# A change to a kernel

A Trainium2 kernel in raw Bass. Each change is traced through the code before it is run; then its result is given, and at the end why.

## The inputs

From the reference program:

~~~python
D_MODEL = 2048
BATCH = 1
SEQ = 256
DEPTH = 2
MEM_LEN = 256
N_MIXERS = 2
HEAD_DIM = 128
MIX_WIDTH = D_MODEL
CROSS_HEADS = 4
CROSS_WIDTH = CROSS_HEADS * HEAD_DIM
TOK_WIDTH = MIX_WIDTH - CROSS_WIDTH
CONV_WIDTH = 3
DIFF_HEAD_DIM = 64
DIFF_HEADS = TOK_WIDTH // (2 * DIFF_HEAD_DIM)
IN_WIDTH = 3 * TOK_WIDTH + CROSS_WIDTH + MIX_WIDTH
ROPE_THETA = 10000.0
RMS_EPS = 1e-6
Q_BLOCK = 128
NEG_BIG = -1e30
N_CONV_LAYERS = (DEPTH + 1) // 2
N_DIFF_LAYERS = DEPTH // 2
kernel_name = "hybrid_shortconv_diffattn_memxattn"
_drawn_inputs = setup_inputs
def setup_inputs(seed: int = 0) -> dict:
    key = jax.random.key(seed)
    ks = jax.random.split(key, 14)
    f32 = jnp.float32
    x = jax.random.normal(ks[0], (BATCH, SEQ, D_MODEL), f32)
    mem = jax.random.normal(ks[1], (BATCH, MEM_LEN, D_MODEL), f32)
    offsets = jax.random.randint(ks[2], (BATCH, 1), 0, 1024, dtype=jnp.int32)
    positions = offsets + jnp.arange(SEQ, dtype=jnp.int32)[None, :]
    pre_norm = 1.0 + 0.05 * jax.random.normal(ks[3], (DEPTH, D_MODEL), f32)
    post_norm = 1.0 + 0.05 * jax.random.normal(ks[4], (DEPTH, D_MODEL), f32)
    mem_norm = 1.0 + 0.05 * jax.random.normal(ks[5], (DEPTH, D_MODEL), f32)
    w_in = jax.random.normal(ks[6], (DEPTH, D_MODEL, IN_WIDTH), f32) * D_MODEL ** -0.5
    w_kv_mem = jax.random.normal(ks[7], (DEPTH, D_MODEL, 2 * CROSS_WIDTH), f32) * D_MODEL ** -0.5
    w_out = jax.random.normal(ks[8], (DEPTH, MIX_WIDTH, D_MODEL), f32) * MIX_WIDTH ** -0.5
    conv_w = jax.random.normal(ks[9], (N_CONV_LAYERS, TOK_WIDTH, CONV_WIDTH), f32) * CONV_WIDTH ** -0.5
    diff_lambda = 0.1 * jax.random.normal(ks[10], (N_DIFF_LAYERS, 4, DIFF_HEAD_DIM), f32)
    diff_subln = 1.0 + 0.05 * jax.random.normal(ks[11], (N_DIFF_LAYERS, 2 * DIFF_HEAD_DIM), f32)
    return {"x": x, "mem": mem, "positions": positions, "pre_norm": pre_norm,
            "post_norm": post_norm, "mem_norm": mem_norm, "w_in": w_in,
            "w_kv_mem": w_kv_mem, "w_out": w_out, "conv_w": conv_w,
            "diff_lambda": diff_lambda, "diff_subln": diff_subln}
def setup_inputs(seed=0):
    import zlib
    import numpy as np
    out = dict(_drawn_inputs(seed))
    spreads = {}
    factors = {'mem_norm': 8.0, 'diff_lambda': 4.473, 'diff_subln': 8.0}
    for name, (base, spread) in spreads.items():
        noise = np.random.default_rng([zlib.crc32(name.encode()), seed]).standard_normal(out[name].shape)
        drawn = base * np.exp(spread * noise) if base else spread * noise
        out[name] = __import__('jax').numpy.asarray(drawn.astype(out[name].dtype))
    for name, factor in factors.items():
        out[name] = (out[name] * factor).astype(out[name].dtype)
    return out
~~~

## The kernel

This version passes the check below. Parts that the changes do not touch are left out, as marked.

~~~python
import math
import numpy as np
import concourse.bass as bass
from concourse import mybir
D_MODEL, SEQ, MEM_LEN, DEPTH = 2048, 256, 256, 2
HEAD_DIM, CROSS_HEADS, DIFF_DIM, CONV_WIDTH = 128, 4, 64, 3
CROSS_WIDTH = CROSS_HEADS * HEAD_DIM
TOK_WIDTH = D_MODEL - CROSS_WIDTH
ROPE_THETA, RMS_EPS, NEG_BIG = 10000.0, 1e-6, -1e30
P = 128
KT = D_MODEL // P
TT = SEQ // P
BCOLS = 256
ACOLS = 512
UNIT = 1024
SLOTS = 4
B_UNITS = KT * BCOLS // UNIT
A_UNITS = KT * ACOLS // UNIT
B_KT = KT // B_UNITS
K_KT = UNIT // CROSS_WIDTH
A_KT = KT // A_UNITS
PAIRS = TOK_WIDTH // BCOLS
QM_COL = 3 * TOK_WIDTH
GATE_COL = QM_COL + CROSS_WIDTH
XGATE_COL = GATE_COL + TOK_WIDTH
OUT_ORDER = [0, 2, 4, 6, 8, 12, 14, 10]
STORES = [(0, 0, 1024), (0, 1024, 2048)] + [(1, ACOLS * g, ACOLS * (g + 1)) for g in range(4)]
LAMBDA_INIT = 0.8 - 0.6 * math.exp(-0.3 * 1)
TWO_PI = (6.28125, 2029 / 2 ** 20, 2 * math.pi - 6.28125 - 2029 / 2 ** 20)
ROUND = 1.5 * 2.0 ** 23
PI_BELOW = 3.1415925
# ... lines 32 to 35 left out
G_MIX, U_MIX = 7, 32
# ... lines 37 to 40 left out
G_V, U_V = 40, 184
G_PAIR, U_PAIR = 43, 208
G_XG1, U_XG1 = 61, 280
G_OUT1, U_OUT1 = 63, 288
UNITS = U_OUT1 + 4 * A_UNITS
STEPS = KT // 2
N_MEM0, N_X, N_H1 = 0, STEPS, 2 * STEPS
def columns_before(G, row_groups):
    return G - row_groups
class Steps:
    def __init__(self, eng, sem, base=0):
        self.eng, self.sem, self.base, self.n = eng, sem, base, 0
    def did(self, ins):
        ins.then_inc(self.sem, 1)
        self.n += 1
    def need(self):
        if isinstance(self.base, int) and self.base + self.n == 0:
            return
        self.eng.wait_ge(self.sem, self.base + self.n)
def build(nc, x_in, mem_in, positions, pre_norm, post_norm, mem_norm, w_in, w_kv_mem, w_out,
          conv_w, diff_lambda, diff_subln, rope_consts, out):
    f32, f32r, i32 = mybir.dt.float32, mybir.dt.float32r, mybir.dt.int32
    ALU, ACT, AX = mybir.AluOpType, mybir.ActivationFunctionType, mybir.AxisListType.X
    def sb(name, shape, dt=f32):
        return nc.alloc_sbuf_tensor(name, shape, dt).ap()
    XA = sb("hT_split", [P, KT, 2 * SEQ], f32r)
    xc_at = -(-nc.sbuf_base // 32) * 32
    XC = sb("branchT_split", [P, KT, 2 * SEQ], f32r)
    memT = nc.alloc_sbuf_tensor_at("memT_plain", [P, KT, MEM_LEN], f32, offset=xc_at).ap()
    xb_at = -(-nc.sbuf_base // 32) * 32
    XB = sb("memT_split", [P, KT, 2 * MEM_LEN], f32r)
    L1 = nc.alloc_sbuf_tensor_at("layer1_area", [P, KT * 2 * MEM_LEN], f32, offset=xb_at).ap()
    xres = sb("x_residual", [P, TT, D_MODEL])
    S = sb("stage_area", [P, 2 * D_MODEL])
    raw = sb("raw_ring", [P, SLOTS, UNIT])
    whi = sb("hi_ring", [P, SLOTS, UNIT], f32r)
    wlo = sb("lo_ring", [P, SLOTS, UNIT], f32r)
# ... lines 78 to 88 left out
    gT = sb("normT", [P, 2 * DEPTH * KT])
# ... lines 90 to 93 left out
    V = S[:, 0:TT * TOK_WIDTH].rearrange("p (t d) -> p t d", t=TT)
# ... lines 95 to 99 left out
    def l1(at):
        return L1[:, at:at + 512]
# ... lines 102 to 129 left out
    y_root, y_part, y_half, root_begun = cols[:, 86:88], cols[:, 88:90], cols[:, 90:92], cols[:, 92:93]
    ps = nc.alloc_psum_tensor("psum", [P, 8, 512], f32).ap()
    def banks(s):
        return ps[:, 2 * s:2 * s + 2, :]
    score = ps[:, 4:8, :].rearrange("p (m b) c -> p m b c", b=2)
    score1 = score[:, :, 0, :].rearrange("p m (h k) -> p m h k", h=2)
    score0 = score[:, :, 1, 0:256].rearrange("p m (h k) -> p m h k", h=2)
    def sem(name):
        return nc.alloc_semaphore(name)
    raw_loaded = [sem(f"raw_loaded{i}") for i in range(SLOTS)]
    hi_ready, lo_ready = sem("hi_ready"), sem("lo_ready")
    unit_done, half_done = sem("unit_done"), sem("half_done")
    small_copied = sem("small_copied")
    bank_free = sem("bank_free")
    mem_loaded = [sem(f"mem_loaded{i}") for i in range(STEPS)]
    x_loaded, misc_loaded = [sem(f"x_loaded{i}") for i in range(TT)], sem("misc_loaded")
    x_again = sem("x_loaded_again")
    mem_rows_loaded, pre_rows_loaded = sem("mem_norm_loaded"), sem("pre_norm_loaded")
    unit_begun, hi_begun, lo_begun = sem("first_unit_half"), sem("first_hi_half"), sem("first_lo_half")
    keys_half, tile_turned = sem("first_keys_half_done"), sem("first_tile_turned")
    gpost_loaded, out_stored = sem("gpost_loaded"), sem("out_stored")
    qrot_loaded, krot_loaded = sem("qrot_loaded"), sem("krot_loaded")
    late_loaded = sem("positions_lambda_loaded")
    mem_squared, x_squared, x_new = sem("mem_squared"), sem("x_squared"), sem("x_new")
    y_squared, y_taken = sem("y_squared"), sem("y_taken")
    ident_step, const_ready = sem("ident_step"), sem("const_ready")
    tr_done, tr_hi, tr_lo = sem("tr_done"), sem("tr_hi"), sem("tr_lo")
    kept_even, kept_odd = sem("mem_kept_even"), sem("mem_kept_odd")
    mem1_hi, mem1_lo = sem("mem1_hi"), sem("mem1_lo")
    norm_turned, norm_ready = sem("norm_turned"), sem("norm_ready")
    diag_ready, row_done, row_copied = sem("diag_ready"), sem("row_done"), sem("row_copied")
    xs_ready = sem("xs_ready")
    angle_ready, table_ready = sem("angle_ready"), sem("table_ready")
    km_ready = sem("km_ready")
    xs_done, xmax_ready, xexp_done, xprob_ready = (sem("xscore_done"), sem("xmax_ready"),
                                                   sem("xexp_done"), sem("xprob_ready"))
    xt_done, xpt_ready, xo_done, xo_taken = sem("xturn_done"), sem("xprobT_ready"), sem("xout_done"), sem("xout_taken")
    tanh_done, branch_ready = sem("tanh_done"), sem("branch_ready")
# ... lines 168 to 173 left out
    X_SCALE, D_SCALE = HEAD_DIM ** -0.5, DIFF_DIM ** -0.5
# ... lines 175 to 177 left out
    def _(sp):
        def unit(u, slot, dst, src):
            if not isinstance(u, int) or u >= SLOTS:
                sp.wait_ge(lo_ready, u - SLOTS + 1)
            sp.dma_start(dst, src).then_inc(raw_loaded[slot], 16)
        def column_group(u, w, col, at={}):
            w = w.rearrange("(k p) n -> p k n", p=P)
            for n in range(B_UNITS):
                if n in at:
                    at[n]()
                unit(u + n, n % SLOTS, raw[:, n % SLOTS, :].rearrange("p (k c) -> p k c", k=B_KT),
                     w[:, B_KT * n:B_KT * (n + 1), bass.ds(col, BCOLS)])
        def row_group(u, w, col, order):
            w = w.rearrange("(k p) n -> p k n", p=P)
            for n, k in enumerate(order):
                unit(u + n, n % SLOTS, raw[:, n % SLOTS, :].rearrange("p (k c) -> p k c", k=A_KT),
                     w[:, k:k + A_KT, col:col + ACOLS])
        in_order = list(range(0, KT, A_KT))
        mem_v = mem_in[0].rearrange("(t p) d -> p t d", p=P)
        x_v = x_in[0].rearrange("(t p) d -> p t d", p=P)
        def load_mem(i):
            part = slice(2 * P * i, 2 * P * (i + 1))
            sp.dma_start(mem_raw[:, :, part], mem_v[:, :, part]).then_inc(mem_loaded[i], 16)
        def load_x(t):
            sp.dma_start(xres[:, t, :], x_v[:, t, :]).then_inc(x_loaded[t], 16)
        def load_rest():
            sp.dma_start(cols[:, 0:2], rope_consts).then_inc(misc_loaded, 16)
            sp.dma_start(subg_raw, diff_subln[0].rearrange("(p a) -> p a", a=1)).then_inc(misc_loaded, 16)
            sp.dma_start(convw.rearrange("p (t k) -> p t k", k=CONV_WIDTH),
                         conv_w[0].rearrange("(t p) k -> p t k", p=P)).then_inc(misc_loaded, 16)
        def first_keys(w):
            w = w.rearrange("(k p) n -> p k n", p=P)[:, :, 0:CROSS_WIDTH]
            load_mem(0)
            sp.dma_start(raw[:, 0, 0:CROSS_WIDTH], w[:, 0, :]).then_inc(unit_begun, 16)
            sp.dma_start(raw[:, 0, CROSS_WIDTH:], w[:, 1, :]).then_inc(raw_loaded[0], 16)
            for n in range(1, STEPS):
                load_mem(n)
                unit(n, n % SLOTS, raw[:, n % SLOTS, :].rearrange("p (k c) -> p k c", k=K_KT),
                     w[:, K_KT * n:K_KT * (n + 1), :])
                if n in (5, 6):
                    load_x(n - 5)
        def memory(l, u):
            if l == 0:
                first_keys(w_kv_mem[0])
                load_rest()
            else:
                for i in range(2):
                    column_group(u + B_UNITS * i, w_kv_mem[l], BCOLS * i)
            row_group(u + 2 * B_UNITS, w_kv_mem[l], CROSS_WIDTH, in_order)
        memory(0, U_KM0)
        for i in range(2):
            column_group(U_QM0 + B_UNITS * i, w_in[0], QM_COL + BCOLS * i)
        for i in range(2):
            column_group(U_XG0 + B_UNITS * i, w_in[0], XGATE_COL + BCOLS * i)
        with sp.Fori(0, PAIRS) as j:
            for g, col in enumerate((0, 2 * TOK_WIDTH, TOK_WIDTH, GATE_COL)):
                column_group(j * (4 * B_UNITS) + (U_MIX + B_UNITS * g), w_in[0], j * BCOLS + col)
        for g in range(4):
            row_group(U_OUT0 + A_UNITS * g, w_out[0], ACOLS * g, OUT_ORDER)
# ... lines 237 to 241 left out
        def swap_halves(G, src, dst, loaded):
            sp.wait_ge(bank_free, G + 1)
            for b in range(4):
                o = 32 * (b ^ 1)
                sp.dma_start(dst[32 * b:32 * b + 32, :], src[o:o + 32, :]).then_inc(loaded, 16)
        def pair(p, first=False):
            for g, col in enumerate((0, TOK_WIDTH, GATE_COL)):
                column_group(p * (3 * B_UNITS) + (U_PAIR + B_UNITS * g), w_in[1], p * BCOLS + col)
                if g == 0 and not first:
                    swap_halves(p * 3 + (G_PAIR - 2), kT, krot, krot_loaded)
            swap_halves(p * 3 + G_PAIR, qT, qrot, qrot_loaded)
# ... lines 253 to 260 left out
        for n, (t, lo_col, hi_col) in enumerate(STORES):
            sp.wait_ge(out_ready, n + 1)
            sp.dma_start(out[0, P * t:P * (t + 1), lo_col:hi_col], xres[:, t, lo_col:hi_col]).then_inc(out_stored, 16)
        sp.wait_ge(out_stored, 16 * len(STORES))
    @block.gpsimd
    def _(pool):
        nc.gpsimd.memset(ident, 0.0).then_inc(ident_step, 1)
        nc.gpsimd.memset(mask, 0.0).then_inc(ident_step, 1)
        nc.gpsimd.memset(ones, 1.0).then_inc(const_ready, 1)
        pool.wait_ge(ident_step, 2)
        nc.gpsimd.affine_select(out=ident, in_=ident, compare_op=ALU.not_equal, fill=1.0, base=0,
                                pattern=[[-1, P]], channel_multiplier=1).then_inc(const_ready, 1)
        nc.gpsimd.affine_select(out=mask, in_=mask, compare_op=ALU.is_ge, fill=NEG_BIG, base=0,
                                pattern=[[-1, P]], channel_multiplier=1).then_inc(const_ready, 1)
    @block.tensor
    def _(pe):
        mm = nc.tensor.matmul
        def first_bank_wait(G):
            if not isinstance(G, int) or G >= 2:
                pe.wait_ge(bank_free, G - 1)
        def column_group(G, u, s, X, x_steps=None, at={}):
            first_bank_wait(G)
            for n in range(B_UNITS):
                if n in at:
                    at[n]()
                if x_steps is not None:
                    pe.wait_ge(tr_lo, x_steps + 2 * (n + 1))
                pe.wait_ge(lo_ready, u + n + 1)
                hi = whi[:, n % SLOTS, :].rearrange("p (k c) -> p k c", k=B_KT)
                lo = wlo[:, n % SLOTS, :].rearrange("p (k c) -> p k c", k=B_KT)
                for k in range(B_KT):
                    kt = B_KT * n + k
                    for c in range(2):
                        o = banks(s)[:, c, :]
                        mm(o, hi[:, k, P * c:P * (c + 1)], X[:, kt, :], start=kt == 0, stop=False)
                        last = mm(o[:, SEQ:], lo[:, k, P * c:P * (c + 1)], X[:, kt, 0:SEQ],
                                  start=False, stop=kt == KT - 1)
                last.then_inc(unit_done, 1)
        def first_keys(X):
            def k_tile(n, k, tiles):
                kt = K_KT * n + k
                at = slice(CROSS_WIDTH * k, CROSS_WIDTH * (k + 1))
                hi, lo = whi[:, n % SLOTS, at], wlo[:, n % SLOTS, at]
                for c in tiles:
                    mm(ps[:, c, :], hi[:, P * c:P * (c + 1)], X[:, kt, :], start=kt == 0, stop=False)
                    last = mm(ps[:, c, SEQ:], lo[:, P * c:P * (c + 1)], X[:, kt, 0:SEQ], start=False, stop=kt == KT - 1)
                return last
            pe.wait_ge(tile_turned, 1)
            pe.wait_ge(lo_begun, 1)
            k_tile(0, 0, range(4))
            mem_turn(1)
            pe.wait_ge(tr_lo, N_MEM0 + 1)
            pe.wait_ge(lo_ready, 1)
            k_tile(0, 1, range(4)).then_inc(unit_done, 1)
            for n in range(1, STEPS - 1):
                mem_turn(n + 1)
                pe.wait_ge(tr_lo, N_MEM0 + n + 1)
                pe.wait_ge(lo_ready, n + 1)
                for k in range(K_KT):
                    last = k_tile(n, k, range(4))
                last.then_inc(unit_done, 1)
            pe.wait_ge(tr_lo, N_MEM0 + STEPS)
            pe.wait_ge(lo_ready, STEPS)
            for tiles, done in (((0, 1), keys_half), ((2, 3), unit_done)):
                for k in range(K_KT):
                    last = k_tile(STEPS - 1, k, tiles)
                last.then_inc(done, 1)
        def row_group(G, u, s, X, order, before=None, at={}, half_first=False):
            first_bank_wait(G)
            steps = [(n, (0, 1)) for n in range(A_UNITS)]
            if half_first:
                steps = steps[:-SLOTS] + [(n, (t,)) for t in range(TT) for n in range(A_UNITS - SLOTS, A_UNITS)]
            for n, tiles in steps:
                if 0 in tiles:
                    if n in at:
                        at[n]()
                    if before:
                        before(n)
                    pe.wait_ge(lo_ready, u + n + 1)
                hi = whi[:, n % SLOTS, :].rearrange("p (k c) -> p k c", k=A_KT)
                lo = wlo[:, n % SLOTS, :].rearrange("p (k c) -> p k c", k=A_KT)
# ... lines 342 to 351 left out
                if 1 in tiles:
                    last.then_inc(unit_done, 1)
                elif n == A_UNITS - 1:
                    last.then_inc(half_done, 1)
        def turn(n, src, ready=None):
            if n >= 4:
                pe.wait_ge(tr_lo, n - 3)
                if n < 4 + STEPS:
                    pe.wait_ge(kept_odd if n % 2 else kept_even, (n - 4) // 2 + 1)
            if ready:
                ready()
            for k in range(2):
                kt = 2 * (n % STEPS) + k
                for t in range(TT):
                    last = nc.tensor.transpose(ps[:, 4 + n % 4, 256 * k + P * t:256 * k + P * (t + 1)],
                                               src[:, t, P * kt:P * (kt + 1)], ident)
            last.then_inc(tr_done, 1)
        def cross_scores(l):
            pe.wait_ge(km_ready, l + 1)
            for h in range(CROSS_HEADS):
                for t in range(TT):
                    last = mm(ps[:, 4 + h, 256 * t:256 * (t + 1)], qmT[:, h, P * t:P * (t + 1)],
                              kmT[:, h, :], start=True, stop=True)
            last.then_inc(xs_done, 1)
        def cross_turn(l):
            pe.wait_ge(xprob_ready, l + 1)
            for h in range(CROSS_HEADS):
                for m in range(MEM_LEN // P):
                    for t in range(TT):
                        last = nc.tensor.transpose(ps[:, 4 + h, 256 * m + P * t:256 * m + P * (t + 1)],
                                                   xprob[l][:, 2 * h + t, P * m:P * (m + 1)], ident)
                last.then_inc(xt_done, 1)
        def cross_values(l):
            pe.wait_ge(xpt_ready, 4 * (l + 1))
            for h in range(CROSS_HEADS):
                for m in range(MEM_LEN // P):
                    last = mm(ps[:, 4 + h // 2, 256 * (h % 2):256 * (h % 2) + 256],
                              vm[:, m, P * h:P * (h + 1)], xprobT[l][:, h, 256 * m:256 * (m + 1)],
                              start=m == 0, stop=m == 1)
            last.then_inc(xo_done, 1)
        in_order = list(range(0, KT, A_KT))
        pe.wait_ge(const_ready, 3)
        def idle_turns(n):
            for _ in range(n):
                nc.tensor.transpose(ps[:, 6, 0:P], ident, ident)
        idle_turns(10)
        pe.wait_ge(mem_rows_loaded, 16)
        nc.tensor.transpose(ps[:, 7, 0:32], mem_rows, ident[0:32, 0:32]).then_inc(norm_turned, 1)
        def mem_turn(n):
            pe.wait_ge(mem_loaded[n], 16)
            if n == 3:
                pe.wait_ge(norm_ready, 1)
            turn(N_MEM0 + n, mem_raw)
        def turns_of(first, steps, src, ready=None):
            def run():
                if ready:
                    ready()
                for n in steps:
                    turn(first + n, src)
            return run
# ... lines 412 to 414 left out
        def rows_turn():
            pe.wait_ge(diag_ready, 2)
            pe.wait_ge(tr_lo, STEPS)
            pe.wait_ge(pre_rows_loaded, 16)
            nc.tensor.transpose(ps[:, 7, 256:288], pre_rows, ident[0:32, 0:32]).then_inc(norm_turned, 1)
            for t in range(TT):
                last = mm(ps[:, 7, P * t:P * (t + 1)], ones, diag[:, P * t:P * (t + 1)], start=True, stop=True)
            last.then_inc(row_done, 1)
        def x_ready():
            pe.wait_ge(xs_ready, 2)
            pe.wait_ge(row_copied, 1)
            pe.wait_ge(norm_ready, 2)
# ... lines 427 to 441 left out
        def y_wait(i):
            pe.wait_ge(y_squared, 2 * i + 2)
        def branch_wait(counts):
            def before(n):
                if n in counts:
                    pe.wait_ge(branch_ready, counts[n])
            return before
# ... lines 449 to 472 left out
        def diff_turn(p):
            pe.wait_ge(w_ready, p + 1)
            for h in range(2):
                for b in range(3):
                    last = nc.tensor.transpose(ps[:, 4 + h, P * b:P * (b + 1)],
                                               prob[:, h, 0, P * b:P * (b + 1)], ident)
            last.then_inc(wt_done, 1)
        def diff_values(p):
            pe.wait_ge(wt_ready, p + 1)
            for h in range(2):
                o = ps[:, 6, 256 * h:256 * (h + 1)]
                v = [V[:, t, bass.ds(p * (2 * P) + P * h, P)] for t in range(TT)]
                mm(o[:, 0:P], probT[:, h, 0:P], v[0], start=True, stop=True)
                mm(o[:, P:], probT[:, h, P:2 * P], v[0], start=True, stop=False)
                last = mm(o[:, P:], probT[:, h, 2 * P:], v[1], start=False, stop=True)
            last.then_inc(pv_done, 1)
        def diff_out_turn(p):
            pe.wait_ge(on_ready, p + 1)
            for g in range(4):
                last = nc.tensor.transpose(ps[:, 7, P * g:P * (g + 1)], o_sb[:, g, :], ident)
            last.then_inc(n_done, 1)
        def diff_scores(p, first=False):
            pe.wait_ge(rope_done, p * 2 + 2)
            if not first:
                pe.wait_ge(o_taken, p)
            for h in range(2):
                for t in range(TT):
                    for m in range(2):
                        o, rows = (score0 if t == 0 else score1)[:, m, h, :], slice(DIFF_DIM * m, DIFF_DIM * (m + 1))
                        last = mm(o, qT[rows, 256 * h + P * t:256 * h + P * (t + 1)],
                                  kT[rows, 256 * h:256 * h + P * (t + 1)], start=True, stop=True)
            last.then_inc(s_done, 1)
        def pair(p, s, first=False, second=False):
            G, u = p * 3 + G_PAIR, p * (3 * B_UNITS) + U_PAIR
            column_group(G, u, s, XA, at={} if first else {1: lambda: diff_scores(p - 1, second)})
            column_group(G + 1, u + B_UNITS, 1 - s, XA,
                         at={} if first else {2: lambda: diff_turn(p - 1), 3: lambda: diff_values(p - 1)})
            column_group(G + 2, u + 2 * B_UNITS, s, XA, at={} if first else {2: lambda: diff_out_turn(p - 1)})
# ... lines 511 to 529 left out
    def _(act):
        run = nc.scalar.activation
# ... lines 532 to 535 left out
        def high(u, n, n0=0):
            for i in range(n0, n):
                slot = i % SLOTS
                act.wait_ge(raw_loaded[slot], (u + (i - slot)) * (16 // SLOTS) + 16)
                if not isinstance(u, int) or u + i >= SLOTS:
                    act.wait_ge(unit_done, u + (i - SLOTS + 1))
                run(whi[:, slot, :], raw[:, slot, :], ACT.Copy).then_inc(hi_ready, 1)
        def take_small(G, u, s):
            act.wait_ge(unit_done, u + B_UNITS)
            if not isinstance(G, int) or G >= 1:
                act.wait_ge(bank_free, G)
            run(small, banks(s)[:, :, SEQ:], ACT.Copy).then_inc(small_copied, 1)
        def ahead(u, n, at):
            for i in range(n):
                if i in at:
                    at[i]()
                high(u + SLOTS, i + 1, i)
        def column_group(G, u, s, at={}):
            ahead(u, B_UNITS, at)
            take_small(G, u, s)
        def row_group(G, u, s, outs, scale=None, at={}):
            ahead(u, A_UNITS, at)
            act.wait_ge(unit_done, u + A_UNITS)
            act.wait_ge(bank_free, G)
            if scale is None:
                run(outs, banks(s), ACT.Copy).then_inc(bank_free, 1)
            else:
                run(outs[:, 0, :], banks(s)[:, 0, :], ACT.Copy, scale=scale[:, 0:1])
                run(outs[:, 1, :], banks(s)[:, 1, :], ACT.Copy, scale=scale[:, 1:2]).then_inc(bank_free, 1)
        def out_group(i, u, s, at={}):
            ahead(u, min(A_UNITS, UNITS - (u + SLOTS)), at)
            for t in range(TT):
                if i == 2 * 4 - 1 and t == 0:
                    act.wait_ge(half_done, 1)
                else:
                    act.wait_ge(unit_done, u + A_UNITS)
                if t == 1 and i < 7:
                    act.wait_ge(y_taken, i + 1)
# ... lines 574 to 583 left out
        def begin_roots():
            act.wait_ge(const_ready, 3)
            run(root_begun, ident[:, 0:1], ACT.Sqrt)
        def squares(src, junk, dst, done):
            run(junk, src, ACT.Square, accum_out=dst).then_inc(done, 1)
        def turned(n, X, g0):
            act.wait_ge(tr_done, n + 1)
            for k in range(2):
                kt = 2 * (n % STEPS) + k
                last = run(X[:, kt, 0:256], ps[:, 4 + n % 4, 256 * k:256 * (k + 1)], ACT.Copy,
                           scale=gT[:, g0 + kt:g0 + kt + 1])
            last.then_inc(tr_hi, 1)
        def keep(n):
            act.wait_ge(tr_lo, n + 1)
            run(memT[:, 2 * n:2 * n + 2, :], ps[:, 4 + n % 4, :].rearrange("p (k t) -> p k t", k=2), ACT.Copy)\
                .then_inc(kept_even, 1)
        def scaled_again(steps):
            for n in steps:
                act.wait_ge(kept_odd if n % 2 else kept_even, n // 2 + 1)
                for kt in (2 * n, 2 * n + 1):
                    last = run(XB[:, kt, 0:256], memT[:, kt, :], ACT.Copy, scale=gT[:, 3 * KT + kt:3 * KT + kt + 1])
                last.then_inc(mem1_hi, 1)
        def cross_exp(l):
            act.wait_ge(xmax_ready, l + 1)
            for g in range(2 * CROSS_HEADS):
                run(xprob[l][:, g, :], ps[:, 4 + g // 2, 256 * (g % 2):256 * (g % 2) + 256], ACT.Exp,
                    bias=xnegmax[:, g:g + 1], scale=X_SCALE, accum_out=xsum[:, g:g + 1]).then_inc(xexp_done, 1)
        def cross_take(l):
            for h in range(CROSS_HEADS):
                act.wait_ge(xt_done, 4 * l + h + 1)
                run(xprobT[l][:, h, :], ps[:, 4 + h, :], ACT.Copy).then_inc(xpt_ready, 1)
        def steps_of(first, steps, X, g0):
            return lambda: [turned(first + n, X, g0) for n in steps]
        def half_squares(src, half, t, column, done):
            part = slice(half * (D_MODEL // 2), (half + 1) * (D_MODEL // 2))
            at = 4 * half + column
            run(sq_junk[:, t, :], src[:, t, part], ACT.Square, accum_out=half_ss[:, at:at + 1]).then_inc(done, 1)
        def mem_squares(half, t):
            for i in range(4 * half, 4 * half + 4):
                act.wait_ge(mem_loaded[i], 16)
            if half:
                act.wait_ge(mem_squared, 1 + t)
            half_squares(mem_raw, half, t, t, mem_squared)
        MEM_HALVES = {3: (0, 0), 4: (0, 1), 5: (1, 0), 6: (1, 1)}
        act.wait_ge(norm_ready, 1)
        turned(N_MEM0, XB, 2 * KT)
        act.wait_ge(unit_begun, 16)
        run(whi[:, 0, 0:CROSS_WIDTH], raw[:, 0, 0:CROSS_WIDTH], ACT.Copy).then_inc(hi_begun, 1)
        act.wait_ge(raw_loaded[0], 16)
        run(whi[:, 0, CROSS_WIDTH:], raw[:, 0, CROSS_WIDTH:], ACT.Copy).then_inc(hi_ready, 1)
        keep(0)
        for n in range(1, STEPS):
            high(0, n + 1, n)
            turned(N_MEM0 + n, XB, 2 * KT)
            if n in MEM_HALVES:
                mem_squares(*MEM_HALVES[n])
            if n % 2 == 0:
                keep(n)
        def x_squares(half, t):
            act.wait_ge(x_loaded[t], 16)
            act.wait_ge(*((x_squared, 1 + t) if half else (mem_squared, 3 + t)))
            half_squares(xres, half, t, 2 + t, x_squared)
        def take_keys(i):
            act.wait_ge(*((unit_done, STEPS) if i else (keys_half, 1)))
            if i:
                act.wait_ge(bank_free, 1)
            run(small, banks(i)[:, :, SEQ:], ACT.Copy).then_inc(small_copied, 1)
        high(STEPS, 1)
        x_squares(0, 0)
        take_keys(0)
# ... lines 654 to 660 left out
        row_group(G_VM0, U_VM0, 0, vm, scale=mem_rstd, at={6: steps_of(N_X, range(4), XA, 0)})
        column_group(G_QM0, U_QM0, 1, at={0: steps_of(N_X, range(4, 8), XA, 0)})
        act.wait_ge(tr_lo, N_X + STEPS)
        act.dma_start(xres, x_in[0].rearrange("(t p) d -> p t d", p=P)).then_inc(x_again, 16)
        scaled_again(range(4))
        column_group(G_QM0 + 1, U_QM0 + B_UNITS, 0)
        scaled_again(range(4, 8))
        def tanh_of(G, src, dst):
            act.wait_ge(bank_free, G + 1)
            run(dst, src, ACT.Tanh, scale=0.5).then_inc(tanh_done, 1)
        column_group(G_XG0, U_XG0, 1)
        tanh_of(G_XG0, val0, xin)
# ... lines 673 to 676 left out
        with act.Fori(0, PAIRS) as j:
            for g in range(4):
                G = j * 4 + (G_MIX + g)
# ... lines 680 to 691 left out
        row_group(G_VM1, U_VM1, G_VM1 % 2, vm, scale=mem_rstd,
                  at={1: steps_of(N_H1, range(4), XA, KT), 4: steps_of(N_H1, range(4, 8), XA, KT)})
        act.wait_ge(tr_lo, N_H1 + STEPS)
        act.dma_start(pos_i, positions[0:1, :].partition_broadcast(P)[:, 0, :]).then_inc(late_loaded, 16)
        act.dma_start(lam_in, diff_lambda.rearrange("l a d -> l (a d)").partition_broadcast(P)[:, 0, :])\
# ... lines 697 to 699 left out
        def tables():
            act.wait_ge(angle_ready, 1)
            run(cosT, cosT, ACT.Sin)
            run(sinT, sinT, ACT.Sin)
            run(lam_exp, lam_dot, ACT.Exp).then_inc(table_ready, 1)
        for g in range(3):
            row_group(G_V + g, U_V + A_UNITS * g, (G_V + g) % 2, V[:, :, ACOLS * g:ACOLS * (g + 1)],
# ... lines 707 to 711 left out
        def take_weights(p):
            act.wait_ge(wt_done, p + 1)
            run(probT, ps[:, 4:6, 0:3 * P], ACT.Copy).then_inc(wt_ready, 1)
        def take_values(p):
            act.wait_ge(pv_done, p + 1)
            o = ps[:, 6, :].rearrange("p (g e) -> p g e", g=4)
            run(o_sb, o, ACT.Copy).then_inc(o_copied, 1)
            for g in range(4):
                run(o_sq[:, g, :], o[:, g, :], ACT.Square, accum_out=ss[:, 4 + g:5 + g]).then_inc(o_copied, 1)
        def exps(p):
            act.wait_ge(max_ready, p + 1)
            for m in range(2):
                for h in range(2):
                    for t in range(TT):
                        i = 4 * m + 2 * h + t
                        run(prob[:, h, m, P * t:P * (1 + 2 * t)], (score0 if t == 0 else score1)[:, m, h, :],
                            ACT.Exp, bias=xnegmax[:, i:i + 1], scale=D_SCALE,
                            accum_out=xsum[:, i:i + 1]).then_inc(exp_done, 1)
        def pair(p, s, first=False):
            G, u = p * 3 + G_PAIR, p * (3 * B_UNITS) + U_PAIR
            column_group(G, u, s, at={} if first else {2: lambda: exps(p - 1)})
            column_group(G + 1, u + B_UNITS, 1 - s,
                         at={} if first else {2: lambda: take_weights(p - 1), 3: lambda: take_values(p - 1)})
            column_group(G + 2, u + 2 * B_UNITS, s)
            tanh_of(G + 2, val1, tanh1)
# ... lines 737 to 749 left out
    def _(dve):
        V_ = nc.vector
        MULT, ADD, SUB, MAX, MIN = ALU.mult, ALU.add, ALU.subtract, ALU.max, ALU.min
        def low(u, n, n0=0):
            for i in range(n0, n):
                slot = i % SLOTS
                dve.wait_ge(hi_ready, u + (i + 1))
                V_.tensor_tensor(wlo[:, slot, :], raw[:, slot, :], whi[:, slot, :].bitcast(f32), SUB)\
                  .then_inc(lo_ready, 1)
        def combine(G, columns, u, s, dst):
            dve.wait_ge(lo_ready, u + (SLOTS + B_UNITS))
            dve.wait_ge(small_copied, columns + 1)
            V_.tensor_tensor(dst, banks(s)[:, :, 0:SEQ], small, ADD).then_inc(bank_free, 1)
        def ahead(u, n, at, first=0):
            for i in range(first, n):
                if i in at:
                    at[i]()
                low(u + SLOTS, i + 1, i)
        def column_group(G, columns, u, s, dst, at={}):
            ahead(u, B_UNITS, at)
            combine(G, columns, u, s, dst)
        def row_group(u, at={}, first=0):
            ahead(u, min(A_UNITS, UNITS - (u + SLOTS)), at, first)
        def turned(n, X, g0):
            dve.wait_ge(tr_hi, n + 1)
            for k in range(2):
                kt = 2 * (n % STEPS) + k
                last = V_.scalar_tensor_tensor(X[:, kt, 256:512], ps[:, 4 + n % 4, 256 * k:256 * (k + 1)],
                                               gT[:, g0 + kt:g0 + kt + 1], X[:, kt, 0:256].bitcast(f32),
                                               MULT, SUB)
            last.then_inc(tr_lo, 1)
        def scaled_again(steps):
            for n in steps:
                dve.wait_ge(mem1_hi, n + 1)
                for kt in (2 * n, 2 * n + 1):
                    last = V_.scalar_tensor_tensor(XB[:, kt, 256:512], memT[:, kt, :],
                                                   gT[:, 3 * KT + kt:3 * KT + kt + 1], XB[:, kt, 0:256].bitcast(f32),
                                                   MULT, SUB)
                last.then_inc(mem1_lo, 1)
# ... lines 789 to 806 left out
                st.did(V_.scalar_tensor_tensor(t, t, -0.5, v, MULT, MULT))
                st.need()
                st.did(V_.scalar_tensor_tensor(dst, t, 1.5, dst, ADD, MULT))
        def split_branch(st, src, k):
            hi_v, lo_v = XC[:, k, 0:SEQ], XC[:, k, SEQ:]
            st.need()
            st.did(V_.tensor_scalar(hi_v, src, 1.0, None, MULT))
            st.need()
            V_.tensor_tensor(lo_v, src, hi_v.bitcast(f32), SUB).then_inc(branch_ready, 1)
        st = Steps(dve, dve_step)
        dve.wait_ge(norm_turned, 1)
        V_.tensor_copy(gT[:, 2 * KT:4 * KT], ps[:, 7, 0:32]).then_inc(norm_ready, 1)
        dve.wait_ge(norm_ready, 1)
        def steps_of(first, steps, X, g0):
            return lambda: [turned(first + n, X, g0) for n in steps]
        def op(ins):
            st.did(ins)
            st.need()
        def first_tile(kt):
            return V_.scalar_tensor_tensor(XB[:, kt, 256:512], ps[:, 4, 256 * kt:256 * (kt + 1)],
                                           gT[:, 2 * KT + kt:2 * KT + kt + 1], XB[:, kt, 0:256].bitcast(f32),
                                           MULT, SUB)
        def first_low(half):
            dve.wait_ge(*((hi_ready, 1) if half else (hi_begun, 1)))
            part = slice(CROSS_WIDTH * half, CROSS_WIDTH * (half + 1))
            V_.tensor_tensor(wlo[:, 0, part], raw[:, 0, part], whi[:, 0, part].bitcast(f32), SUB)\
              .then_inc(lo_ready if half else lo_begun, 1)
        def keep(n):
            dve.wait_ge(tr_lo, n + 1)
            V_.tensor_copy(memT[:, 2 * n:2 * n + 2, :], ps[:, 4 + n % 4, :].rearrange("p (k t) -> p k t", k=2))\
              .then_inc(kept_odd, 1)
        dve.wait_ge(tr_hi, 1)
        first_tile(0).then_inc(tile_turned, 1)
        first_low(0)
        first_tile(1).then_inc(tr_lo, 1)
        first_low(1)
        for n in range(1, STEPS):
            low(0, n + 1, n)
            turned(N_MEM0 + n, XB, 2 * KT)
            if n % 2:
                keep(n)
        def token_stats():
            dve.wait_ge(mem_squared, 4)
            dve.wait_ge(x_squared, 4)
            op(V_.tensor_tensor(ss[:, 0:4], half_ss[:, 0:4], half_ss[:, 4:8], ADD))
            rsqrt(st, both_rstd, ss[:, 0:4], D_MODEL, between=lambda: low(STEPS, 6, 4))
            st.need()
        def row_diagonals():
            dve.wait_ge(const_ready, 3)
            for t in range(TT):
                V_.tensor_scalar(diag[:, P * t:P * (t + 1)], ident, mem_rstd[:, t:t + 1], None, MULT)\
                  .then_inc(diag_ready, 1)
        def combine_keys(i, lows):
            dve.wait_ge(lo_ready, lows)
            dve.wait_ge(small_copied, i + 1)
            V_.tensor_tensor(kmT[:, 2 * i:2 * i + 2, :], banks(i)[:, :, 0:SEQ], small, ADD).then_inc(bank_free, 1)
# ... lines 863 to 869 left out
        def scale_keys(l):
            dve.wait_ge(bank_free, (G_KM0, G_KM1)[l] + 2)
            V_.tensor_tensor(kmT, kmT, row, MULT).then_inc(km_ready, 1)
        def take_row():
            dve.wait_ge(norm_turned, 2)
            dve.wait_ge(row_done, 1)
            V_.tensor_copy(gT[:, 0:2 * KT], ps[:, 7, 256:288]).then_inc(norm_ready, 1)
            V_.tensor_copy(mem_rstd_row, ps[:, 7, 0:256]).then_inc(row_copied, 1)
        def scale_x(dst):
            for t in range(TT):
                V_.tensor_scalar(dst[:, t, :], xres[:, t, :], x_rstd[:, t:t + 1], None, MULT).then_inc(xs_ready, 1)
        def scale_h1():
            dve.wait_ge(x_squared, 4 + TT)
            rsqrt(st, x_rstd, ss[:, 2:4], D_MODEL)
            st.need()
            scale_x(y_all)
        def first_tokens():
            row_diagonals()
            scale_x(xres)
# ... lines 889 to 898 left out
        def silu_twice(tanhs, tanh, gate, dst):
            dve.wait_ge(tanh_done, tanhs)
            return V_.scalar_tensor_tensor(dst, tanh, 1.0, gate, ADD, MULT)
        def cross_max(l):
            dve.wait_ge(xs_done, l + 1)
            op(V_.tensor_reduce(xmax, ps[:, 4:8, :].rearrange("p h (t k) -> p (h t) k", t=2), AX, MAX))
            V_.tensor_scalar(xnegmax, xmax, -X_SCALE, None, MULT).then_inc(xmax_ready, 1)
        def cross_normalise(l):
            dve.wait_ge(xexp_done, 8 * (l + 1))
            op(V_.reciprocal(xrcp, xsum))
            for g in range(8):
                last = V_.tensor_scalar(xprob[l][:, g, :], xprob[l][:, g, :], xrcp[:, g:g + 1], None, MULT)
                if g < 7:
                    st.did(last)
            last.then_inc(xprob_ready, 1)
# ... lines 914 to 923 left out
            def mixer_group(g, dst):
                column_group(G + g, c + g, u + B_UNITS * g, (G_MIX + g) % 2, dst)
                dve.wait_ge(bank_free, G + (g + 1))
# ... lines 927 to 952 left out
        def out_group(i, u, s, at={}):
            row_group(u, at)
            g, l = i % 4, i // 4
            dve.wait_ge(unit_done, u + A_UNITS)
            dve.wait_ge(gpost_loaded, 16 * (l + 1))
            part = slice(ACOLS * g, ACOLS * (g + 1))
            V_.tensor_tensor(y_all[:, 1, part], banks(s)[:, 1, :], gpost[:, part], MULT).then_inc(y_taken, 1)
            dve.wait_ge(y_squared, 2 * i + 1)
            V_.tensor_tensor(y_all[:, 0, part], banks(s)[:, 0, :], gpost[:, part], MULT).then_inc(bank_free, 1)
        def y_norm():
            op(V_.tensor_reduce(ss[:, 0:2], y_ss.rearrange("p (t g) -> p t g", t=TT), AX, ADD))
            rsqrt(st, y_rstd, ss[:, 0:2], D_MODEL)
            st.need()
# ... lines 966 to 971 left out
        def add_y(t):
            V_.scalar_tensor_tensor(xres[:, t, :], y_all[:, t, :], y_rstd[:, t:t + 1], xres[:, t, :], MULT, ADD)\
              .then_inc(x_new, 1)
# ... lines 975 to 1015 left out
        def two(ap):
            return ap.rearrange("p (c t) -> p c t", c=2)
        def rope(st, loaded, loads, t, rot):
            dve.wait_ge(loaded, loads)
            st.did(V_.tensor_tensor(two(rot), two(rot), sin2, MULT))
            st.did(V_.tensor_tensor(two(t), two(t), cos2, MULT))
            st.need()
            V_.tensor_tensor(t, t, rot, ADD).then_inc(rope_done, 1)
        def out_norm(st, p):
            dve.wait_ge(o_copied, p * 5 + 5)
            rsqrt(st, o_rstd, ss[:, 4:8], HEAD_DIM, o_eps)
            st.need()
            V_.tensor_tensor(o_sb, o_sb, o_rstd.unsqueeze(2).broadcast_to([P, 4, P]), MULT)\
              .then_inc(on_ready, 1)
        def out_take(st, p, parity):
            dve.wait_ge(n_done, p + 1)
            V_.scalar_tensor_tensor(br1, two(ps[:, 7, :]), subg, sgate[parity], MULT, MULT).then_inc(o_taken, 1)
            dve.wait_ge(o_taken, p + 1)
            split_branch(st, br1, bass.ds(p * 2, 2))
        def softmax_max(st, p):
            dve.wait_ge(s_done, p + 1)
            for sc in (score0, score1[:, :, :, P:]):
                st.did(V_.tensor_tensor(sc, sc, mask4, ADD))
            st.need()
            mx = xmax.rearrange("p (m h t) -> p m h t", m=2, h=2)
            st.did(V_.tensor_reduce(mx[:, :, :, 0], score0, AX, MAX))
            st.did(V_.tensor_reduce(mx[:, :, :, 1], score1, AX, MAX))
            st.need()
            V_.tensor_scalar(xnegmax, xmax, -D_SCALE, None, MULT).then_inc(max_ready, 1)
# ... lines 1045 to 1061 left out
            def rope_queries():
                rope(st, qrot_loaded, p * 64 + 64, qT, qrot)
            def rope_keys():
                rope(st, krot_loaded, p * 64 + 64, kT, krot)
# ... lines 1066 to 1085 left out
        def cross_branch(i, tanhs):
            G = G_XG1 + i
            dve.wait_ge(bank_free, G + 1)
            op(silu_twice(tanhs, tanh1, val1, val1))
            op(V_.scalar_tensor_tensor(val1, val1, 0.5, crossT1[:, 2 * i:2 * i + 2, :], MULT, MULT))
            split_branch(st, val1, slice(12 + 2 * i, 14 + 2 * i))
# ... lines 1092 to 1102 left out
        def y_known():
            dve.wait_ge(y_squared, 14)
            op(V_.tensor_reduce(y_half, y_ss.rearrange("p (t g) -> p t g", t=TT)[:, :, 0:3], AX, ADD))
            V_.tensor_scalar(y_part, y_half, 1.0 / D_MODEL, RMS_EPS, MULT, ADD).then_inc(part_ready, 1)
        row_group(U_OUT1 + 3 * A_UNITS, at={2: y_known})
        part, last_banks = slice(3 * ACOLS, 4 * ACOLS), banks((G_OUT1 + 3) % 2)
        def y_minus_half(t):
            dve.wait_ge(y_squared, 15 + t)
            op(V_.tensor_scalar(rs_v[:, t:t + 1], y_ss[:, 4 * t + 3:4 * t + 4], 1.0 / D_MODEL, y_part[:, t:t + 1],
                                MULT, ADD))
            st.did(V_.tensor_scalar(y_half[:, t:t + 1], rs_v[:, t:t + 1], -0.5, None, MULT))
        def y_rstd_of(t):
            y, half, about = y_rstd[:, t:t + 1], y_half[:, t:t + 1], rs_t[:, t:t + 1]
            dve.wait_ge(root_ready, t + 1)
            op(V_.reciprocal(y, y_root[:, t:t + 1]))
            op(V_.scalar_tensor_tensor(about, y, y, half, MULT, MULT))
            op(V_.scalar_tensor_tensor(y, about, 1.5, y, ADD, MULT))
        def finish(t, lo_col, hi_col):
            cols_ = slice(lo_col, hi_col)
            V_.scalar_tensor_tensor(xres[:, t, cols_], y_all[:, t, cols_], y_rstd[:, t:t + 1],
                                    xres[:, t, cols_], MULT, ADD).then_inc(out_ready, 1)
# ... lines 1124 to 1135 left out
_INS = ['x', 'mem', 'positions', 'pre_norm', 'post_norm', 'mem_norm', 'w_in', 'w_kv_mem', 'w_out',
        'conv_w', 'diff_lambda', 'diff_subln']
def kernel(**inputs):
# ... lines 1139 to 1142 left out
    def give(name, a):
        arrays[f"in_{name}_dram"] = a
        args.append(nc.dram_tensor(f"in_{name}_dram", a.shape, mybir.dt.from_np(a.dtype),
                                   kind="ExternalInput").ap())
# ... lines 1147 to 1152 left out
    args.append(nc.dram_tensor("out_0_dram", (1, SEQ, D_MODEL), mybir.dt.float32,
# ... lines 1154 to 1158 left out
~~~

## The check

Each version is built for the chip and then run in the instruction-level simulator with its race detector on. The run must end, and the outputs must be finite and agree with the reference within bounds. A version can fail by a data race, a semaphore race, a deadlock, NaN or inf, wrong values, a read of memory that it has not written, or a refusal by the build. The simulator fills memory that was never written with NaN and refuses most reads of bytes that still belong to an earlier tile.

## Change 1, to the kernel above

~~~diff
--- before.py
+++ after.py
@@ -145,8 +145,9 @@
     x_loaded, misc_loaded = [sem(f"x_loaded{i}") for i in range(TT)], sem("misc_loaded")
     x_again = sem("x_loaded_again")
     mem_rows_loaded, pre_rows_loaded = sem("mem_norm_loaded"), sem("pre_norm_loaded")
-    unit_begun, hi_begun, lo_begun = sem("first_unit_half"), sem("first_hi_half"), sem("first_lo_half")
-    keys_half, tile_turned = sem("first_keys_half_done"), sem("first_tile_turned")
+    unit_begun = [sem(f"unit{n}_first_half") for n in range(2)]
+    hi_begun, lo_begun = sem("first_hi_halves"), sem("first_lo_halves")
+    keys_half, tile_hi, tile_turned = sem("first_keys_half_done"), sem("first_tiles_hi"), sem("first_tiles_turned")
     gpost_loaded, out_stored = sem("gpost_loaded"), sem("out_stored")
     qrot_loaded, krot_loaded = sem("qrot_loaded"), sem("krot_loaded")
     late_loaded = sem("positions_lambda_loaded")
@@ -207,15 +208,16 @@
                          conv_w[0].rearrange("(t p) k -> p t k", p=P)).then_inc(misc_loaded, 16)
         def first_keys(w):
             w = w.rearrange("(k p) n -> p k n", p=P)[:, :, 0:CROSS_WIDTH]
-            load_mem(0)
-            sp.dma_start(raw[:, 0, 0:CROSS_WIDTH], w[:, 0, :]).then_inc(unit_begun, 16)
-            sp.dma_start(raw[:, 0, CROSS_WIDTH:], w[:, 1, :]).then_inc(raw_loaded[0], 16)
-            for n in range(1, STEPS):
+            for n in range(2):
+                load_mem(n)
+                sp.dma_start(raw[:, n, 0:CROSS_WIDTH], w[:, 2 * n, :]).then_inc(unit_begun[n], 16)
+                sp.dma_start(raw[:, n, CROSS_WIDTH:], w[:, 2 * n + 1, :]).then_inc(raw_loaded[n], 16)
+            for n in range(2, STEPS):
                 load_mem(n)
                 unit(n, n % SLOTS, raw[:, n % SLOTS, :].rearrange("p (k c) -> p k c", k=K_KT),
                      w[:, K_KT * n:K_KT * (n + 1), :])
-                if n in (5, 6):
-                    load_x(n - 5)
+                if n in (6, 7):
+                    load_x(n - 6)
         def memory(l, u):
             if l == 0:
                 first_keys(w_kv_mem[0])
@@ -305,14 +307,15 @@
                     mm(ps[:, c, :], hi[:, P * c:P * (c + 1)], X[:, kt, :], start=kt == 0, stop=False)
                     last = mm(ps[:, c, SEQ:], lo[:, P * c:P * (c + 1)], X[:, kt, 0:SEQ], start=False, stop=kt == KT - 1)
                 return last
-            pe.wait_ge(tile_turned, 1)
-            pe.wait_ge(lo_begun, 1)
-            k_tile(0, 0, range(4))
-            mem_turn(1)
-            pe.wait_ge(tr_lo, N_MEM0 + 1)
-            pe.wait_ge(lo_ready, 1)
-            k_tile(0, 1, range(4)).then_inc(unit_done, 1)
-            for n in range(1, STEPS - 1):
+            for n in range(2):
+                pe.wait_ge(tile_turned, n + 1)
+                pe.wait_ge(lo_begun, n + 1)
+                k_tile(n, 0, range(4))
+                mem_turn(n + 1)
+                pe.wait_ge(tr_lo, N_MEM0 + n + 1)
+                pe.wait_ge(lo_ready, n + 1)
+                k_tile(n, 1, range(4)).then_inc(unit_done, 1)
+            for n in range(2, STEPS - 1):
                 mem_turn(n + 1)
                 pe.wait_ge(tr_lo, N_MEM0 + n + 1)
                 pe.wait_ge(lo_ready, n + 1)
@@ -625,14 +628,26 @@
                 act.wait_ge(mem_squared, 1 + t)
             half_squares(mem_raw, half, t, t, mem_squared)
         MEM_HALVES = {3: (0, 0), 4: (0, 1), 5: (1, 0), 6: (1, 1)}
+        def first_high(n, half):
+            act.wait_ge(raw_loaded[n] if half else unit_begun[n], 16)
+            part = slice(CROSS_WIDTH * half, CROSS_WIDTH * (half + 1))
+            run(whi[:, n, part], raw[:, n, part], ACT.Copy).then_inc(hi_ready if half else hi_begun, 1)
+        def first_tile(n, k):
+            act.wait_ge(tr_done, n + 1)
+            kt = 2 * n + k
+            run(XB[:, kt, 0:256], ps[:, 4 + n, 256 * k:256 * (k + 1)], ACT.Copy, scale=gT[:, 2 * KT + kt:2 * KT + kt + 1])\
+                .then_inc(tr_hi if k else tile_hi, 1)
+        first_high(0, 0)
         act.wait_ge(norm_ready, 1)
-        turned(N_MEM0, XB, 2 * KT)
-        act.wait_ge(unit_begun, 16)
-        run(whi[:, 0, 0:CROSS_WIDTH], raw[:, 0, 0:CROSS_WIDTH], ACT.Copy).then_inc(hi_begun, 1)
-        act.wait_ge(raw_loaded[0], 16)
-        run(whi[:, 0, CROSS_WIDTH:], raw[:, 0, CROSS_WIDTH:], ACT.Copy).then_inc(hi_ready, 1)
+        first_tile(0, 0)
+        first_tile(0, 1)
+        first_high(0, 1)
         keep(0)
-        for n in range(1, STEPS):
+        first_high(1, 0)
+        first_tile(1, 0)
+        first_high(1, 1)
+        first_tile(1, 1)
+        for n in range(2, STEPS):
             high(0, n + 1, n)
             turned(N_MEM0 + n, XB, 2 * KT)
             if n in MEM_HALVES:
@@ -822,25 +837,31 @@
         def op(ins):
             st.did(ins)
             st.need()
-        def first_tile(kt):
-            return V_.scalar_tensor_tensor(XB[:, kt, 256:512], ps[:, 4, 256 * kt:256 * (kt + 1)],
-                                           gT[:, 2 * KT + kt:2 * KT + kt + 1], XB[:, kt, 0:256].bitcast(f32),
-                                           MULT, SUB)
-        def first_low(half):
-            dve.wait_ge(*((hi_ready, 1) if half else (hi_begun, 1)))
+        def first_tile(n, k):
+            dve.wait_ge(tr_hi if k else tile_hi, n + 1)
+            kt = 2 * n + k
+            V_.scalar_tensor_tensor(XB[:, kt, 256:512], ps[:, 4 + n, 256 * k:256 * (k + 1)],
+                                    gT[:, 2 * KT + kt:2 * KT + kt + 1], XB[:, kt, 0:256].bitcast(f32), MULT, SUB)\
+              .then_inc(tr_lo if k else tile_turned, 1)
+        def first_low(n, half):
+            dve.wait_ge(hi_ready if half else hi_begun, n + 1)
             part = slice(CROSS_WIDTH * half, CROSS_WIDTH * (half + 1))
-            V_.tensor_tensor(wlo[:, 0, part], raw[:, 0, part], whi[:, 0, part].bitcast(f32), SUB)\
+            V_.tensor_tensor(wlo[:, n, part], raw[:, n, part], whi[:, n, part].bitcast(f32), SUB)\
               .then_inc(lo_ready if half else lo_begun, 1)
         def keep(n):
             dve.wait_ge(tr_lo, n + 1)
             V_.tensor_copy(memT[:, 2 * n:2 * n + 2, :], ps[:, 4 + n % 4, :].rearrange("p (k t) -> p k t", k=2))\
               .then_inc(kept_odd, 1)
-        dve.wait_ge(tr_hi, 1)
-        first_tile(0).then_inc(tile_turned, 1)
-        first_low(0)
-        first_tile(1).then_inc(tr_lo, 1)
-        first_low(1)
-        for n in range(1, STEPS):
+        first_low(0, 0)
+        first_tile(0, 0)
+        first_tile(0, 1)
+        first_low(0, 1)
+        first_low(1, 0)
+        first_tile(1, 0)
+        first_low(1, 1)
+        first_tile(1, 1)
+        keep(1)
+        for n in range(2, STEPS):
             low(0, n + 1, n)
             turned(N_MEM0 + n, XB, 2 * KT)
             if n % 2:
~~~

### Trace

1. The hunks, in diff order.
   - Semaphores: `unit_begun` becomes a list of two, and `tile_hi` is new. `hi_begun`, `lo_begun` and `tile_turned` now count to 2.
   - SP `first_keys`: units 0 and 1 are each loaded as two halves into `raw[:, 0]` and `raw[:, 1]`. `load_x` moves from n = 5, 6 to n = 6, 7.
   - PE `first_keys`: the split form runs for n = 0 and 1 on banks 0 to 3, with `mem_turn(1)` and `mem_turn(2)` inside.
   - ACT: `first_high(n, half)` and `first_tile(n, k)` handle `whi` slots 0 and 1, `XB` tiles 0 to 3, and PSUM banks 4 and 5. The general loop starts at 2.
   - DVE: `first_tile(n, k)` and `first_low(n, half)` do the same for `wlo` and `XB[..., 256:512]`. `keep(1)` is now explicit, and the loop starts at 2.

2. Loads. For n = 1, `raw[:, 1, 0:512]` comes from `w[:, 2, :]` and the rest from `w[:, 3, :]`. The old unit 1 took `w[:, 2:4, :]` with k = 2 by 512 columns, so the bytes are the same. Does slot 1's count still fit? The second half gives `raw_loaded[1]` 16 and the first gives `unit_begun[1]` 16. For i = 5, `high` waits for (0 + 5 - 1) * 4 + 16 = 32, which is unit 1's 16 plus unit 5's 16. Unit 5 waits for `lo_ready` 2, the increment of `first_low(1, 1)`. Does that cover the readers of the first half? `first_low(1, 0)` is earlier on the same DVE queue, and both ACT copies precede the `hi_begun` and `hi_ready` values those subtractions wait for. Each in-flight half has its own semaphore, so neither wait can be met by the other load. This closes.

3. `load_x(0)` now follows unit 6 and `load_x(1)` follows unit 7. Unit 7 waits for `lo_ready` 4, which DVE reaches in its loop at n = 3. ACT waits on `x_loaded[t]` only in `x_squares`, after its n = 7 trip. `mem_squares(1, 1)` at n = 6 needs `mem_loaded[4..7]`. `load_mem(7)` follows unit 6 and `load_x(0)`, neither of which waits for that square. No cycle.

4. Counts on ACT and DVE.
   - ACT gives `hi_begun` 1, `tile_hi` 1, `tr_hi` 1, `hi_ready` 1, then waits for `tr_lo` 1 in `keep(0)`. Next come `hi_begun` 2, `tile_hi` 2, `hi_ready` 2 and `tr_hi` 2.
   - DVE waits for `hi_begun` 1, `tile_hi` 1, `tr_hi` 1 (giving `tr_lo` 1), `hi_ready` 1, `hi_begun` 2, `tile_hi` 2, `hi_ready` 2, `tr_hi` 2 (giving `tr_lo` 2).
   - DVE's waits follow ACT's order, and `tr_lo` 1 needs nothing later than ACT's `tr_hi` 1. From n = 2, `turned` waits for `tr_hi` 3 and `low` for `hi_ready` 3, which fits.

5. PE. At n = 0 it waits for `tile_turned` 1 and `lo_begun` 1, runs tile kt = 0, then `mem_turn(1)` into bank 5. It then waits for `tr_lo` 1 and `lo_ready` 1 and runs kt = 1. At n = 1 it waits for `tile_turned` 2 and `lo_begun` 2, runs kt = 2, does `mem_turn(2)` into bank 6, waits for `tr_lo` 2 and `lo_ready` 2, and runs kt = 3. ACT's `first_tile(1, 0)` needs `tr_done` 2, from `mem_turn(1)`, which comes before PE's wait for `tile_turned` 2. `mem_turn(3)` needs `norm_ready` 1, given long before. `unit_done` reaches 2 before n = 2, and the start flag stays at kt = 0. No deadlock and no wrong accumulation.

6. Data and reuse. `gT[:, 32:64]` is written by DVE's copy with `norm_ready`, and both engines wait for that value before using it. `first_high(0, 0)` runs ahead of the wait but reads only `raw`. Each lo half of `XB` waits for its own hi half: k = 0 by `tile_hi`, k = 1 by `tr_hi`. `turn(4)` overwrites bank 4 after `tr_lo` 1 and `kept_even` 1. `turn(5)` overwrites bank 5 after `tr_lo` 2 and `kept_odd` 1 from `keep(1)`. Values and reuse close.

7. Can ACT and DVE be in one PSUM bank together? ACT's `first_tile(0, 0)` reads `ps[:, 4, 0:256]` and increments `tile_hi`. DVE, waiting for `tile_hi` 1, then reads `ps[:, 4, 0:256]` in `scalar_tensor_tensor`. ACT's next instruction is `first_tile(0, 1)`, which reads `ps[:, 4, 256:512]`. Its only wait is `act.wait_ge(tr_done, n + 1)`, already met. Bank 4 holds 512 fp32 columns, so both halves are in the same 2 KiB bank on all four quadrants. The columns are disjoint, but the collision goes by bank × quadrant.

8. Does any semaphore order that pair? DVE's read would have to finish before ACT's second read, for example by an ACT wait on `tile_turned`, or DVE's first read would have to come after ACT's second, for example by a wait for `tr_hi` 1. ACT first waits for DVE at `keep(0)`, after its second tile. DVE waits for `tr_hi` only before its own second tile. The removed line `dve.wait_ge(tr_hi, 1)` stood ahead of both DVE tiles and ordered them after both ACT reads; its replacement does not.

9. Bank 5 repeats this. `first_tile(1, 0)` on ACT gives `tile_hi` 2, and DVE may read `ps[:, 5, 0:256]`. ACT goes on to `first_high(1, 1)` and then reads `ps[:, 5, 256:512]`. The copy between delays it but does not order it after DVE's read.

10. Is a pair of reads a fault? The Trainium skill's page "PSUM — Partial Sum Buffer" says any two different engines on one bank and quadrant at once collide, a ScalarE read with a VectorE read at disjoint columns included. The reads can then return wrong data. The unchanged code guards the same case: general `turned` on DVE waits for `tr_hi` from ACT's last read of the bank, and `keep(0)` waits for `tr_lo`. In `out_group`, DVE waits for `y_squared` 2 * i + 1 before its read of bank t = 0, while ACT waits for `y_taken` before t = 1, alternating readers.

11. Can timing separate the bank 4 pair? ACT's second tile is the very next instruction with its wait met, while DVE starts on the completion of the first. Each covers 256 columns, so overlap is the expected schedule.

12. Weighing. Loads, counts, deadlock and bank reuse close. What remains is the unordered ACT and DVE reads of bank 4, met first, then of bank 5. The residual doubt is whether the check reports two reads; the page's rule on one bank and quadrant and the guards in the passing code point that way. The forecast is a PSUM bank conflict in the first memory tile.

Verdict before the run: it fails with a data race (chance of passing: 17 in 100).

### Result

The version failed with a data race.

~~~text
PsumBankConflict: PSUM bank conflict (core 0): DVE READ(psum) and the earlier Activation READ(psum) both use PSUM bank 4, partitions 0-31, and nothing orders them: the earlier instruction is Activation instruction #6 and engine DVE is only synchronized with Activation instructions through #5.
Prior Instruction I-4587 : ACT Activation wait:S[tr_done]>=1 out=[dt.float32r@memT_split_set+512:[[8192, 128], [1, 256]]] in=[dt.float32@psum_set+2304:[[4096, 128], [1, 256]], 0, dt.float32@normT_set+33:[[64, 128], [1, 1]], 0] func=ActivationFunctionType.Copy  update:S[tr_hi]++1
Current Instruction I-5849 : DVE TensorScalarPtr wait:S[first_tiles_hi]>=1 out=[dt.float32r@memT_split_set+256:[[8192, 128], [1, 256]]] in=[dt.float32@psum_set+2048:[[4096, 128], [1, 256]], dt.float32@normT_set+32:[[64, 128], [1, 1]], dt.float32@memT_split_set:[[8192, 128], [1, 256]]] op0=AluOpType.mult reverse0=False op1=AluOpType.subtract reverse1=False apply_transpose=False is_tensor_scalar_addr=False is_scalar_tensor_tensor=True is_tensor_tensor_scan=False negate_second_output=False  update:S[first_tiles_turned]++1
~~~

## Trying a fix

Steps 7 to 9 found it: ACT's read at `psum_set+2304` is Activation #6, while DVE's read at `+2048` waits only for `first_tiles_hi` 1, covering #5. ACT's second tile must wait for `tile_turned`; this keeps the early half. The shared helper also mends bank 5.

~~~diff
--- before.py
+++ after.py
@@ -634,5 +634,5 @@
             run(whi[:, n, part], raw[:, n, part], ACT.Copy).then_inc(hi_ready if half else hi_begun, 1)
         def first_tile(n, k):
-            act.wait_ge(tr_done, n + 1)
+            act.wait_ge(tile_turned if k else tr_done, n + 1)
             kt = 2 * n + k
             run(XB[:, kt, 0:256], ps[:, 4 + n, 256 * k:256 * (k + 1)], ACT.Copy, scale=gT[:, 2 * KT + kt:2 * KT + kt + 1])\
~~~

Reads of banks 4 and 5 now alternate: ACT, `tile_hi`, DVE, `tile_turned`, ACT, `tr_hi`, DVE. The new wait cannot close a cycle: before each `tile_turned`, DVE needs only ACT increments issued earlier than that wait. The first tile already waited for `tr_done`, so the second inherits it. The residual risk is a second fault that the bank conflict hid, perhaps in left-out lines. Chance of passing: 91 in 100.

The patched version passed the check.

The pass confirms that bank 4's reads are ordered. Bank 5 gets the same line, not tested alone; the patched version was not run on a chip. It cures the fault, giving up the overlap of ACT's second read with DVE's first. "must wait for `tile_turned`" is one option: step 8 also names DVE waiting for `tr_hi`. "only ACT increments" is false: `dve.wait_ge(norm_turned, 1)` waits for PE. ACT has already waited for `norm_ready`, which follows that increment, so the new wait still closes no cycle.

## Why change 1 failed

The deciding rule is the Trainium skill's, on its page "PSUM — Partial Sum Buffer": two engines may not use one bank and quadrant at once, reads and disjoint columns included. Before the change, `dve.wait_ge(tr_hi, 1)` protected both DVE tiles. On a chip, overlapping reads could end the run with error 1004 and wrong values; the failing version was not run there.

The trace in hindsight. The forecast was right; steps 7 and 8 decided it.
Step 8, "ACT first waits for DVE at `keep(0)`": `act.wait_ge(norm_ready, 1)` is an earlier wait on a DVE increment. It precedes both tiles, so it orders nothing here.
Step 10, "ACT's last read of the bank": for even memory steps ACT's `keep(n)` reads the bank later, behind `tr_lo`; `tr_hi` marks the last read of `turned`.
Step 11's "expected schedule" is a guess about timing that the message does not need.
Step 12's doubt whether two reads are reported is settled. Step 9's bank 5 pair is not in the message; the patched version orders it through `tile_turned` at 2.

To carry over. When a handoff in PSUM between two engines is split into finer semaphores, check by bank and quadrant, not by columns: the first engine's next access to that bank and quadrant, read or write, must also be ordered with the second engine's access.
